# A change to a kernel

A Trainium2 kernel in Tile. Each change is traced through the code before it is run; then its result is given, and at the end why.

## The inputs

From the reference program:

~~~python
D_MODEL = 2048
BATCH = 1
SEQ = 256
DEPTH = 1
DEC_BATCH = 8
DEC_SEQ = 8
PAST_LEN = 2048
PAGE_SIZE = 128
D_SSM = D_MODEL // 2
SSM_GROUP = 16
N_SSM_GROUPS = D_SSM // SSM_GROUP
SSM_STATE = 64
D_CONV = D_MODEL // 2
CONV_WIDTH = 31
D_IN_PROJ = D_SSM + 2 * D_CONV + 2 * D_MODEL
N_EXPERT_GROUPS = 4
EXPERTS_PER_GROUP = 8
N_EXPERTS = N_EXPERT_GROUPS * EXPERTS_PER_GROUP
TOP_K_IN_GROUP = 2
D_EXPERT = D_MODEL // 8
ALPHA = (2 * DEPTH) ** 0.25
BETA = (8 * DEPTH) ** -0.25
LN_EPS = 1e-5
ADA_CHUNKS = 6
kernel_name = "gated_s5_conformer_hmoe_decoder_step"
_first_inputs = setup_inputs
_narrow_inputs = setup_inputs
~~~

The reference program's inputs, by name, type and shape:

~~~text
x_prompt: float32 [1, 256, 2048]
x_sample: float32 [8, 8, 2048]
c_prompt: float32 [1, 2048]
c_sample: float32 [8, 2048]
state_ssm_re: float32 [1, 8, 64, 64]
state_ssm_im: float32 [1, 8, 64, 64]
state_conv: float32 [1, 8, 30, 1024]
w_ada: float32 [1, 2048, 12288]
b_ada: float32 [1, 12288]
w_in: float32 [1, 2048, 7168]
ssm_a_re: float32 [1, 64, 64]
ssm_a_im: float32 [1, 64, 64]
ssm_log_dt: float32 [1, 64]
ssm_b_re: float32 [1, 64, 64, 16]
ssm_b_im: float32 [1, 64, 64, 16]
ssm_c_re: float32 [1, 64, 16, 64]
ssm_c_im: float32 [1, 64, 16, 64]
ssm_d: float32 [1, 1024]
w_s5_val: float32 [1, 1024, 2048]
w_s5_gate: float32 [1, 1024, 2048]
conv_w: float32 [1, 31, 1024]
conv_b: float32 [1, 1024]
conv_ln_g: float32 [1, 1024]
conv_ln_b: float32 [1, 1024]
w_conv_pw: float32 [1, 1024, 2048]
w_out: float32 [1, 2048, 2048]
ln1_g: float32 [1, 2048]
ln1_b: float32 [1, 2048]
moe_w_group: float32 [1, 2048, 4]
moe_b_group: float32 [1, 4]
moe_w_router: float32 [1, 2048, 32]
moe_b_router: float32 [1, 32]
moe_w_up: float32 [1, 32, 2048, 256]
moe_w_gate: float32 [1, 32, 2048, 256]
moe_w_down: float32 [1, 32, 256, 2048]
ln2_g: float32 [1, 2048]
ln2_b: float32 [1, 2048]
~~~

## The kernel

This version passes the check below. Parts that the changes do not touch are left out, as marked.

~~~python
import contextlib
import itertools
import math
import numpy as np
import concourse.bass as bass
import concourse.tile as tile
from concourse import mybir
F32 = mybir.dt.float32
F32R = mybir.dt.float32r
BF = mybir.dt.bfloat16
I32 = mybir.dt.int32
AF = mybir.ActivationFunctionType
OP = mybir.AluOpType
AX = mybir.AxisListType.X
PSUM = bass.MemoryType.PSUM
DRAM = bass.MemoryType.DRAM
D = 2048
KT = D // 128
# ... lines 19 to 21 left out
T = SEQ + NB * TS
# ... lines 23 to 25 left out
G = 64
# ... lines 27 to 31 left out
PW = PS + NB * PB + 2
# ... lines 33 to 58 left out
FINS = ORDER[-2 - 4:-2]
LATE = FINS[-2:]
GROUPS, TILES, RARE = [], [], []
# ... lines 62 to 124 left out
def build(tc, A, O):
    nc = tc.nc
    V, S, GP, PE, SY = nc.vector, nc.scalar, nc.gpsimd, nc.tensor, nc.sync
# ... lines 128 to 142 left out
    def acc():
        return pp.tile([128, 512], F32, name="acc", tag="acc", bufs=4)
# ... lines 145 to 150 left out
    def mm(out, l, r, a, b, skip=True):
        return PE.matmul(out, lhsT=l, rhs=r, start=a, stop=b, skip_group_check=skip)
    tt, ts, stt = V.tensor_tensor, V.tensor_scalar, V.scalar_tensor_tensor
    gt = GP.tensor_tensor
    kc = p0.tile([128, C_N], F32, name="kc")
    S.dma_start(out=kc, in_=A["kc"])
# ... lines 157 to 188 left out
    xt = [pr2.tile([128, D], F32, name=f"xt{i}", tag=("Wa", "Wb", "S")[i]) for i in range(3)]
# ... lines 190 to 196 left out
    S.activation(cN[:, 0:128], cN[:, 0:128], AF.Silu)
    S.activation(cN[:KT, 128:256], cN[:KT, 128:256], AF.Silu)
    ps = tpp()
# ... lines 200 to 205 left out
        S.dma_start(out=bn[:96, :128], in_=A["b_ada"][0].rearrange("(k p) -> k p", p=128))
        ps = tpp()
# ... lines 208 to 234 left out
        ps = pp.tile([128, 512], F32, name="adp", tag="adp", bufs=1)
# ... lines 236 to 257 left out
        tt(tmp, y, y, op=OP.mult)
        tt(tmp, tmp, v, op=OP.mult)
        ts(tmp, tmp, -0.5, 1.5, op0=OP.mult, op1=OP.add)
        tt(y, y, tmp, op=OP.mult)
# ... lines 262 to 264 left out
    def ln0():
        st = stg("st")
        mv = stg("mv")
        for i, (t0, n) in enumerate(TOK):
            for c in range(4):
                V.bn_stats(st[:n, 24 * i + 6 * c:24 * i + 6 * c + 6], xt[i][:n, 512 * c:512 * c + 512])
            V.bn_aggr(mv[:n, 2 * i:2 * i + 2], st[:n, 24 * i:24 * i + 24].rearrange("p (c s) -> p c s", s=6))
            rstd_(mv[:n, 2 * i + 1:2 * i + 2], mv[:n, 16 + i:17 + i], mv[:n, 8 + i:9 + i])
            ts(xt[i][:n], xt[i][:n], mv[:n, 2 * i:2 * i + 1], mv[:n, 8 + i:9 + i], op0=OP.subtract, op1=OP.mult)
            stt(mv[:n, 24 + i:25 + i], mv[:n, 2 * i + 1:2 * i + 2], ALPHA, mv[:n, 8 + i:9 + i],
# ... lines 275 to 282 left out
        ps = tpp()
# ... lines 284 to 300 left out
    def exp_(out, x, a, b, c):
# ... lines 302 to 304 left out
        stt(b, a, -0.693145751953125, x, op0=OP.mult, op1=OP.add)
        stt(b, a, -1.42860682030941723e-6, b, op0=OP.mult, op1=OP.add)
# ... lines 307 to 309 left out
        for f in (720, 120, 24, 6, 2, 1):
            stt(out, out, 1.0 / f, b, op0=OP.add, op1=OP.mult)
        ts(out, out, 1.0, None, op0=OP.add)
        tt(out, out, c.bitcast(F32), op=OP.mult)
    def s5_setup():
# ... lines 315 to 320 left out
        ps = tpp()
# ... lines 322 to 329 left out
        tt(w[4], dt_, are, op=OP.mult)
        exp_(mag, w[4], w[2], w[3], wi)
        tt(phi, dt_, aim, op=OP.mult)
# ... lines 333 to 335 left out
        tt(w[5], phi, ph.bitcast(F32), op=OP.subtract)
# ... lines 337 to 346 left out
        tt(n, a, b, op=OP.add)
# ... lines 348 to 354 left out
        for c in (c1, c2, c3):
            stt(a, n, -c, a, op0=OP.mult, op1=OP.add)
            yield 2200
        tt(a, a, b, op=OP.add)
# ... lines 359 to 362 left out
        stt(n, a, -1.0, a, op0=OP.mult, op1=OP.max)
# ... lines 364 to 373 left out
        tt(den, are, are, op=OP.mult)
        tt(t1, aim, aim, op=OP.mult)
        tt(den, den, t1, op=OP.add)
        V.reciprocal(den, den)
        tt(kre, abr, are, op=OP.mult)
        tt(t1, abi, aim, op=OP.mult)
        tt(kre, kre, t1, op=OP.add)
        tt(kre, kre, den, op=OP.mult)
        tt(kim, abi, are, op=OP.mult)
        tt(t1, abr, aim, op=OP.mult)
        tt(kim, kim, t1, op=OP.subtract)
        tt(kim, kim, den, op=OP.mult)
# ... lines 386 to 392 left out
        tt(bb, bN, kr, op=OP.mult)
        tt(t2, bN, ki, op=OP.mult)
# ... lines 395 to 401 left out
        for h in range(2):
            hs = slice(64 * h, 64 * h + 64)
# ... lines 404 to 406 left out
        for f2 in range(4):
# ... lines 408 to 410 left out
            bh, bl = (pr2.tile([128, 512], F32R, name=n, tag="pd", bufs=2) for n in ("bh", "bl"))
# ... lines 412 to 425 left out
        for r in range(2):
            for f4 in range(2):
# ... lines 428 to 431 left out
                for h in range(2):
                    hs = slice(64 * h, 64 * h + 64)
# ... lines 434 to 440 left out
        ps = tpp()
# ... lines 442 to 451 left out
        ps = tpp()
# ... lines 453 to 467 left out
    def gemm(wv, c0, nk, xh, xl, evac):
# ... lines 469 to 473 left out
        def prod(k0, hi, lo):
            if not pss:
                pss.extend(acc() for _ in range(2))
# ... lines 477 to 486 left out
    class Side:
        def __init__(self, *g):
            self.g, self.debt = list(g), 0.0
        def give(self, ns):
            self.debt += ns
            while self.g and self.debt > 0:
                c = next(self.g[0], None)
                if c is None:
# ... lines 495 to 502 left out
    first = [acc() for _ in range(4)] + [s5p() for _ in range(2)]
# ... lines 504 to 514 left out
        ps = tpp()
# ... lines 516 to 525 left out
    for q in range(4):
        for i, _ in enumerate(ada_set([D + 512 * q, 512 * q])):
# ... lines 528 to 545 left out
    def ev_us(j, ps):
# ... lines 547 to 549 left out
        S.dma_start(out=us_d[j], in_=uf)
        S.copy(uh, ps)
        tt(ul, ps, uh.bitcast(F32), op=OP.subtract)
        for x, part in enumerate((uh, ul)):
            sp_ = GP.dma_start(out=u_d[x, j], in_=part)
        if j == 7:
            with tc.issue_after(sp_.ins):
                for h in range(2):
                    GP.dma_start(out=xT_d[8 * h:8 * h + 8].rearrange("k p t -> p k t"), in_=xnT[h])
                GP.dma_start(out=O["conv_s"][0, :, 0:CW - 1 - TS], in_=A["state_conv"][0, :, TS:CW - 1])
# ... lines 560 to 563 left out
    def ev_ua(j, ps):
# ... lines 565 to 567 left out
        pd = pds[c] = pr2.tile([128, PW], F32, name="pd", tag="pd", bufs=2)
        GP.dma_start(out=pd[:4 * (CW - 1), 32:288].rearrange("p (i c) -> p i c", i=2), in_=sc[:, :, 128 * c:128 * c + 128])
    def ev_ub(j, ps):
# ... lines 571 to 573 left out
        a, pd = uca.pop(c), pds.pop(c)
        tt(a[:, :T], a[:, :T], s[:, :T], op=OP.mult)
        def tail():
            ps_ = pd[:, PS:PS + NB * PB].rearrange("p (b t) -> p b t", b=NB)
            tp = tpp()
            for i in range(2):
                PE.transpose(tp[:, 120 * i:120 * i + 120], pd[:120, 32 + 128 * i:160 + 128 * i], ident[:120, :120])
            S.copy(ps_[:, :, 0:CW - 1], tp[:, :240].rearrange("p (b t) -> p b t", b=NB))
            S.copy(ps_[:, :, CW - 1:], a[:, SEQ:T].rearrange("p (b t) -> p b t", b=NB))
            S.copy(pd[:, CW - 1:PS], a[:, :SEQ])
            GP.memset(pd[:, 0:CW - 1], 0.0)
            GP.memset(pd[:, PW - 2:], 0.0)
            GP.dma_start(out=up_d[c], in_=pd)
# ... lines 587 to 592 left out
    def ev_g(j, ps):
        s = stg("gt")
        S.activation(s[:, :T], ps, AF.Sigmoid)
        S.dma_start(out=gt_d[j - 24], in_=s[:, :T])
    y_hl = {}
    spare = {}
    def s5():
# ... lines 600 to 602 left out
        def load(ft):
            Bs = pr2.tile([128, 4, 2, 128], F32R, name="Bs", tag="Bq", bufs=1)
            us = pa.tile([128, 4, T], F32R, name="us", tag="us")
            for q in range(4):
                rows = slice(32 * q, 32 * q + 32)
# ... lines 608 to 613 left out
        spare["T"] = pr2.tile([128, 1920], F32, name="s5T", tag="T")
        spare["S"] = pr2.tile([128, 2048], F32, name="s5S", tag="S")
# ... lines 616 to 618 left out
        for b in range(4):
# ... lines 620 to 634 left out
            for f in range(2):
# ... lines 636 to 644 left out
                qs = slice(q0 + 4 * f, q0 + 4 * f + 4)
# ... lines 646 to 687 left out
            for f in range(2):
                ft = 2 * b + f
                qs = slice(q0 + 4 * f, q0 + 4 * f + 4)
# ... lines 691 to 712 left out
                stt(yg[:, :T], ur, vT[:, ft:ft + 1], py[:, :T], op0=OP.mult, op1=OP.add)
# ... lines 714 to 717 left out
        for r, (np_, ns_) in enumerate((("re_p", "re_s"), ("im_p", "im_s"))):
# ... lines 719 to 722 left out
            GP.dma_start(out=O[np_][0, 0].rearrange("(q h) p -> q (h p)", h=2), in_=e[:32, :128])
            for i in range(2):
# ... lines 725 to 728 left out
                GP.dma_start(out=O[ns_][0, 4 * i:4 * i + 4].rearrange("b (q h) p -> (b q) (h p)", h=2),
# ... lines 730 to 734 left out
    def conv():
        for c in range(8):
            gt(wide, bc(cwS[:, c, :, :, None], [128, 4, 8, 32]), bc(oneh[:, None, None, :], [128, 4, 8, 32]), op=OP.mult)
            for t0, n, o0, m in ((0, CW - 3 + SEQ, 0, SEQ), (PS, NB * PB - 2, SEQ, NB * TS)):
# ... lines 739 to 744 left out
                for r in range(8):
                    rows = slice(0, 128 if r < 7 else 96)
# ... lines 747 to 754 left out
                S.activation(vf[:, c, o0:o0 + m], ps[:, :m], AF.Identity, bias=vT[:, 8 + c:9 + c])
                yield 2000
    def conv_norm():
        yield 3000
        GP.dma_start(out=O["conv_p"][0, 0], in_=e_d[0:30])
        GP.dma_start(out=O["conv_s"][0, :, CW - 1 - TS:CW - 1], in_=e_d[30:94].rearrange("(b t) c -> b t c", b=NB))
        ps = s5p()
# ... lines 762 to 764 left out
        mu = stg("cmu")[:, :T]
        ts(mu, ps[:, :T], 1.0 / DS, None, op0=OP.mult)
        ps = s5p()
        for c in range(8):
            tt(vf[:, c, :], vf[:, c, :], mu, op=OP.subtract)
# ... lines 770 to 775 left out
        rs = wide.rearrange("p j r x -> p (j r x)")[:, :T]
        ts(va, ps[:, :T], 1.0 / DS, None, op0=OP.mult)
        rstd_(va, tm, rs)
        yield 4500
        for c in range(8):
            v = vf[:, c, :]
            tt(v, v, rs, op=OP.mult)
            S.activation(v, v, AF.Silu, bias=vT[:, 24 + c:25 + c], scale=vT[:, 16 + c:17 + c])
# ... lines 784 to 819 left out
    def ada_g2():
        psg = pp.tile([128, 512], F32, name="adp", tag="adp", bufs=1)
        for k in range(KT + 1):
            raws = []
            for i in range(2):
                raw, c = raw_tile(), 5 * D + 1024 * i
# ... lines 826 to 830 left out
            r = slice(0, 128 if k < KT else 1)
# ... lines 832 to 837 left out
        for b in range(4):
            x, r, o = g2[b % 2], slice(32 * b, 32 * b + 32), 32 * (b + 1 - 2 * (b % 2))
# ... lines 840 to 846 left out
    ada_rest = Side(steps(chain(*[ada_set([p * D + 1024 * i, p * D + 1024 * i + 512])
# ... lines 848 to 902 left out
    w36 = pr2.tile([128, KT, 36], F32, name="w36", tag="pd", bufs=2)
# ... lines 904 to 908 left out
    sums = p0.tile([128, 8], F32, name="sums")
    lg, lb = vT[:, 32:48], vT[:, 48:64]
    bal = p0.tile([128, KT], F32, name="bal")
    def prep():
# ... lines 913 to 925 left out
        ps = tpp()
        mm(ps[:, 0:1], ones, q[:, 0:1], True, True)
        ts(q[:, 1:2], ps[:, 0:1], 1.0 / D, None, op0=OP.mult)
        ts(bt, lb, q[:, 1:2], None, op0=OP.subtract)
        tt(gb, lg, bt, op=OP.mult)
        tt(b2, bt, bt, op=OP.mult)
# ... lines 932 to 940 left out
        V.tensor_copy(sums[:, 0:4], ps[:, 8:12])
# ... lines 942 to 956 left out
        ps = tpp()
# ... lines 958 to 961 left out
    xr, late = {}, []
# ... lines 963 to 972 left out
    def fin_out(j):
# ... lines 974 to 980 left out
        def sums_():
# ... lines 982 to 996 left out
            else:
                late.append(lows)
        later.append(sums_)
        S.activation(g[:, :SEQ], rj[:, :SEQ], AF.Identity, scale=gp[:, j, 0, 0:1])
# ... lines 1001 to 1012 left out
    def ev_out(j, ps):
        x, g1 = xr.pop(j), ada[:, 32 + j, :]
        sm = (lambda a: a[:, SEQ:T].rearrange("p (b t) -> p b t", b=NB))
        stt(r[:, j, :SEQ], ps[:, :SEQ], g1[:, 0:1], x[:, :SEQ], op0=OP.mult, op1=OP.add)
# ... lines 1017 to 1040 left out
    def cut(*shape, parts=128):
# ... lines 1042 to 1047 left out
        elif len(shape) == 3:
            a = a.rearrange("p (a b c) -> p a b c", a=shape[0], b=shape[1])
        return a
    x1tok = [pr1.tile([128, D], F32, name=f"x1tok{i}", tag=("ta", "tb", "tc")[i]) for i in range(3)]
    def x1(i):
        t0, n = TOK[i]
        for k4 in range(4):
            ps = acc()
            ph = slice(0, 128) if i < 2 else slice(64 * (k4 // 2), 64 * (k4 // 2) + 64)
# ... lines 1057 to 1063 left out
            S.activation(x1tok[i][ph, c0:c0 + 512], ps[ph], AF.Identity, bias=xs[ph, 1, i:i + 1],
                         scale=xs[ph, 0, i:i + 1])
# ... lines 1066 to 1074 left out
    S.activation(sums[:, 4:5], sums[:, 3:4], AF.Sqrt)
# ... lines 1076 to 1081 left out
    pst = acc()
# ... lines 1083 to 1088 left out
    c_g, c_gg, c_gb, c_b2 = (sums[:, i:i + 1] for i in range(4))
    mu, va, t1, t2, a1, a2, ez, i1, i2 = (cut(3) for _ in range(9))
    xs = p0.tile([128, 2, 3], F32, name="xs")
    fill("gg")
    ts(mu, s_r, 1.0 / D, None, op0=OP.mult)
    tt(t1, mu, mu, op=OP.mult)
    stt(va, s_r2, 1.0 / D, t1, op0=OP.mult, op1=OP.subtract)
    rstd_(va, t1, a1)
    ts(xs[:, 0, :], a1, ALPHA, None, op0=OP.mult)
    stt(xs[:, 1, :], xs[:, 0, :], -1.0, mu, op0=OP.mult, op1=OP.mult)
    fill("gxgx")
    tt(i1, va, a1, op=OP.mult)
    stt(ez, mu, c_g, s_g, op0=OP.mult, op1=OP.subtract)
    tt(ez, ez, a1, op=OP.mult)
    ts(ez, ez, -1.0 / D, None, op0=OP.mult)
    ts(t1, mu, c_gg, None, op0=OP.mult)
    stt(t1, s_gg, -2.0, t1, op0=OP.mult, op1=OP.add)
    tt(t1, t1, mu, op=OP.mult)
    tt(t1, t1, s_ggr2, op=OP.add)
    tt(t1, t1, a1, op=OP.mult)
    stt(t2, mu, c_gb, s_gb, op0=OP.mult, op1=OP.subtract)
    stt(t1, t2, -2.0, t1, op0=OP.mult, op1=OP.add)
    tt(t1, t1, a1, op=OP.mult)
    ts(t1, t1, c_b2, 1.0 / D, op0=OP.add, op1=OP.mult)
    tt(t2, ez, ez, op=OP.mult)
    tt(va, t1, t2, op=OP.subtract)
# ... lines 1115 to 1118 left out
    tt(pcol, a1, a2, op=OP.mult)
    i2d = tt(i2, va, a2, op=OP.mult)
    ts(val[:, :, 0], mu, -1.0, None, op0=OP.mult)
    V.tensor_copy(val[:, :, 1], i1)
    stt(val[:, :, 2], ez, -1.0, i1, op0=OP.mult, op1=OP.mult)
# ... lines 1124 to 1131 left out
    late[0]()
    psv, psl = acc(), psm[2]
# ... lines 1134 to 1149 left out
    def top1(x, n):
# ... lines 1151 to 1153 left out
        tt(oh, x, bc(mx, [128, 3, n]), op=OP.is_lt)
        stt(oh, oh, 1000.0, pl, op0=OP.mult, op1=OP.add)
        V.tensor_reduce(ix, oh, axis=AX, op=OP.min)
        tt(oh, pl, bc(ix, [128, 3, n]), op=OP.is_equal)
# ... lines 1158 to 1161 left out
    tt(ge, gl, bc(gm, [128, 3, 4]), op=OP.subtract)
# ... lines 1163 to 1167 left out
    stt(es, o1, -BIG, es, op0=OP.mult, op1=OP.add)
    m2, o2 = top1(es, 8)
    e2, dn = cut(3, 1), cut(3, 1)
    tt(e2, m2, m1, op=OP.subtract)
# ... lines 1172 to 1178 left out
    bft = pr2.tile([128, 352], BF, name="bft", tag="pd", bufs=2)
    trib, oneb, ohb = bft[:, 0:128], bft[:, 128:256], bft[:, 256:352].rearrange("p (i e) -> p i e", i=3)
    ohd = tt(ohb, oh[0], oh[1], op=OP.add)
    with tc.issue_after(ohd.ins):
        V.tensor_reduce(gsum, ge, axis=AX, op=OP.add)
        stt(dn, e2, 1.0, gsum, op0=OP.add, op1=OP.mult)
# ... lines 1185 to 1199 left out
    stt(keyr, pc[:, 96:128], 32.0, kr[:, R_31E:R_31E + 32], op0=OP.mult, op1=OP.add)
    stt(c4[:, 1:2], pc[:32, 128:129], 32.0, ei[:32], op0=OP.mult, op1=OP.subtract)
# ... lines 1202 to 1232 left out
        tt(tm2, tmp, oh[c], op=OP.mult)
# ... lines 1234 to 1242 left out
    rso = [pr2.tile([108, T], F32R, name="rso", tag="pd", bufs=2) for h in range(2)]
    def sorted_rows(h):
        ps = acc()
# ... lines 1246 to 1250 left out
    for h, p in enumerate((pos, po2)):
        for i in range(3):
            e, o = h1[:, 1 + 3 * h + i, :], oht[:, i, T * h:T * h + T]
            with tc.issue_after(ohd.ins):
                ts(e, iot, p[0][:, i], None, op0=OP.is_equal)
                ohx = stt(o, iot, p[1][:, i], e, op0=OP.is_equal, op1=OP.add)
# ... lines 1257 to 1267 left out
    XS = pm.tile([128, KT, 2 * T + 32], F32, name="XS")
# ... lines 1269 to 1274 left out
    def after(ins):
        return tc.issue_after(ins.ins) if ins is not None else contextlib.nullcontext()
    def loads():
        for rk in ORDER[:-2]:
# ... lines 1279 to 1316 left out
        tt(grp, slot, lane, op=OP.subtract)
# ... lines 1318 to 1332 left out
    for c in range(4):
        tv = [x.rearrange("p (f kk) -> p kk f", kk=4) for x in parts_of[c][:5]]
        for h in range(2):
            for kk in range(4):
                ps = acc()
# ... lines 1338 to 1341 left out
            g = 2 * c + h
            if g == 0:
                lanes()
            if g > 1:
                table(g - 2)
            if 0 < g < 7:
                places(g - 1)
    by_hand2.__exit__(None, None, None)
    V.tensor_copy(wl, pq[:, NT:3 * NT])
    V.tensor_copy(tid, pq[:, :NT])
    by_hand.__exit__(None, None, None)
    close(cmr2)
    cm2, pm2 = pool(name="pm2", bufs=1, side="right", reuse_waits="tile")
    free += [pm2.tile([128, 2048], F32, name=f"ring{NL + i}") for i in range(NR)]
    S1, S2, SEL = ke[:, E_S1:E_S1 + 32], ke[:, E_S2:E_S2 + 64], ke[:, E_SEL:E_SEL + 64]
    A1 = [pm2.tile([128, 128], F32, name=f"A1_{i}") for i in range(2)]
    for a in A1:
        GP.memset(a, 0.0)
    iota1 = p0.tile([128, T], F32, name="iota1", tag="sdb")
    GP.iota(iota1, pattern=[[1, T]], base=1, channel_multiplier=0, allow_small_or_imprecise_dtypes=True)
    hots = [pm2.tile([128, SEQ + 192], F32R, name=f"hot{i}") for i in range(2)]
    for x in hots:
        for c in (SEQ, SEQ + 128):
            GP.tensor_scalar(x[:, c:c + 64], iota1[:, :64], 0.0, None, op0=OP.mult)
    cla, clb = p0.tile([128, 256], F32R, name="cls", tag="sp"), p0.tile([128, 161], F32, name="clu", tag="cwT")
    hots = [(hots[0], cla[:, :128]), (hots[1], cla[:, 128:])]
    oc, u = clb[:, 33:].rearrange("p (j c) -> p j c", j=4), clb[:, :33]
    th = p0.tile([128, 33], F32, name="th", tag="bT")
    GP.iota(th, pattern=[[TS, 33]], base=SEQ + 1 - TS, channel_multiplier=0, allow_small_or_imprecise_dtypes=True)
    GP.memset(th[:, 0:1], 0.0)
    plo = p0.tile([128, 2, 256], F32R, name="plo", tag="h0")
    tidg = p0.tile([128, len(PACKS)], F32, name="tidg")
    wu = p0.tile([128, NT], F32, name="wu")
    tt(wu, wl[:, :NT], wl[:, NT:], op=OP.mult)
    todo = []
    def tick(n=1):
        for _ in range(min(n, len(todo))):
            todo.pop(0)[1]()
    def drain(kind):
        while any(k == kind for k, _ in todo):
            tick()
    def operands(t, xg):
        _, ng, g0, _ = TILES[t]
        for g in range(ng):
            eng = (V, S)[g % 2]
            with after(state.get(g % 2)):
                off = eng.value_load(tab[0:1, g0 + g:g0 + g + 1], min_val=0, max_val=2 * T)
            state[g % 2] = (V.tensor_copy if g % 2 == 0 else S.copy)(xg[:, :, 32 * g:32 * g + 32],
                                                                     XS[:, :, bass.ds(off, 32)])
        return xg
    def beside(n):
        return x1tok[2][:, 1024:1024 + n]
    def up(t, ps, xg, k, w):
        ng = TILES[t][1]
        ksn = 4 // ng
        for g in range(ng):
            q = (k % ksn) * ng + g
            mm(ps[32 * q:32 * q + 32, :], xg[:, k, 32 * g:32 * g + 32], w, k < ksn, k >= KT - ksn)
    HS, HB = 20, 300
    def soon(rk):
        return tc.high_priority(offset=HB) if HB and ORDER.index(rk) >= HS else contextlib.nullcontext()
    def stage_a(tl, n):
        x = []
        for t in tl:
            rk, ng, _, _ = TILES[t]
            if rk in LATE:
                xg = late[t]["xg"]
            elif ng == 2:
                xg = operands(t, beside(64 * KT).rearrange("p (k l) -> p k l", k=KT))
            else:
                if ng == 4:
                    drain("b")
                xg = operands(t, pm2.tile([128, KT, 32 * ng], F32, name="xg", tag=f"xg{ng}", bufs=2 if ng == 1 else 1))
            x.append((t, s5p("up") if ng == 2 else tpp("up"), xg))
        if tl and rk == FINS[-3]:
            before_late()
        for k in range(KT):
            for t, ps, xg in x:
                with soon(rk):
                    up(t, ps, xg, k, wts[rk][k // 4][1][:, k % 4])
# ... lines 1422 to 1428 stand in the diff
        hot, cl = hots[0]
        for c, m, c1 in ((0, SEQ, 0), (SEQ, 64, SEQ + 64)):
            GP.tensor_scalar(hot[:n, c1:c1 + m], iota1[:n, c:c + m], tids[:n], None, op0=OP.is_equal)
        return hot, classes(tids, n, cl)
    def classes(tids, n, cl):
        GP.tensor_scalar(u[:n], th[:n], tids[:n], None, op0=OP.is_le)
        gt(oc[:n], u[:n, None, :32].to_broadcast([n, 4, 32]), u[:n, None, 1:].to_broadcast([n, 4, 32]), op=OP.subtract)
        ps = acc()
        mm(ps[:, :n], oc[:n].rearrange("p j c -> p (j c)"), ident[:n, :n], True, True)
        S.copy(cl[:, :n], ps[:, :n])
        return cl
    def rows_of(b):
        return slice(64 * (b // 2), 64 * (b // 2) + 64)
    def gates(cl, gz):
        gp = acc()
        for b in range(4):
            j = rows_of(b)
            mm(gp[32 * b:32 * b + 32, :], cl[j, :32].bitcast(F32), g2[b % 2][j, :].bitcast(F32), True, True)
        S.copy(gz, gp)
    hi5, lo5, z5 = *(x.rearrange("p a n -> p (a n)") for x in (phi, plo)), beside(512)
    def gate(b, zs, cl):
        z, r = zs[b]
        j, ps = rows_of(b), acc()
        x, y = cl[j, :r.stop - r.start], g2[b % 2][j, :]
        mm(ps[r, :], *((x.bitcast(F32), y.bitcast(F32)) if r.start else (x, y)), True, True)
        tt(z[r, :], z[r, :], ps[r, :], op=OP.mult)
    def halves(b, zs):
        z, r = zs[b]
        S.copy(hi5[r, :], z[r, :])
        tt(lo5[r, :], z[r, :], hi5[r, :].bitcast(F32), op=OP.subtract)
    def parts(o, r, rows, start=True, stop=True):
        mm(o, rows[r], hi5[r, :], start, False)
        mm(o, rows[r], lo5[r, :], False, stop)
    def prompt(b, zs, hot, i):
        o = acc()
        parts(o, zs[b][1], hot[:, 128 * i:128 * i + 128])
        x = x1tok[i][:, 512 * b:512 * b + 512]
        tt(x, x, o, op=OP.add)
    def sample(b, zs, hot, so):
        h = b // 2
        one = zs[b][1] != zs[(b + 2) % 4][1]
        if one or not h:
            so[0] = acc()
        parts(so[0], zs[b][1], hot[:, SEQ + 64 - 64 * h:SEQ + 192 - 64 * h], one or h == 0, one or h == 1)
        if one or h:
            x = x1tok[2][:, 512 * (b % 2):512 * (b % 2) + 512]
            tt(x, x, so[0], op=OP.add)
    def spread(zs, hot, cl):
        so, bs = [None], [0, 2, 1, 3]
        def add(b, b1):
            for i in range(2):
                prompt(b, zs, hot, i)
            sample(b, zs, hot, so)
            if b1:
                halves(b1, zs)
        def begin():
            gate(0, zs, cl)
            halves(0, zs)
        f = [begin]
        for b, b1 in zip(bs, bs[1:] + [None]):
            if b1:
                f += [lambda b1=b1: gate(b1, zs, cl)]
            f += [lambda b=b, b1=b1: add(b, b1)]
        return f
    pk, AFF, GRD, NL2 = {}, 4, 18, 21
    FT = 5
    FL = 8
    ZB = 6
    SA, SB = 4, 1
    fins, fx, late, lt = {}, [], {}, {}
    mv2 = pm2.tile([128, 3, 16], F32, name="mv2")
    def before_fin(t):
        hot, cl = masks(tid[:, t:t + 1], 128)
        gz = beside(1024)[:, 512:]
        gates(cl, gz)
        if not fx:
            fx.append(pm2.tile([128, D], F32, name="fx", tag="xg4", bufs=1))
            fx.append(pm2.tile([128, 2, 128], F32R, name="hx", tag="a4", bufs=1))
        hx = fx[1]
        GP.tensor_scalar(hx.rearrange("p a s -> p (a s)"), iota1[:, :256], 0.0, None, op0=OP.mult)
        for c in range(4):
            r, h = slice(32 * c, 32 * c + 32), c // 2
            GP.tensor_copy(hx[r, c % 2, 64 * h:64 * h + 64], hot[r, SEQ + 64:SEQ + 128].bitcast(F32))
        fins[t] = hot, hx, gz
    def put(o, lhs, r=slice(0, 128), start=True):
# ... lines 1514 to 1516 left out
    def tok(i, c):
        return x1tok[i][:, 512 * c:512 * c + 512]
    def adds(t, i, c):
        hot, hx, _ = fins[t]
        r = slice(32 * c, 32 * c + 32)
        lhs, r = (hot[r, 128 * i:128 * i + 128], r) if i < 2 else (hx[:, c, :], slice(0, 128))
        o = put(acc(), lhs, r)
        if TILES[t][0] == FINS[-3]:
            stt(tok(i, c), o, 1.0, tok(i, c), op0=OP.mult, op1=OP.add, accum_out=mv2[:, i, c:c + 1])
        else:
            tt(tok(i, c), tok(i, c), o, op=OP.add)
    def scale(t, pd):
        tt(z5, pd, fins[t][2], op=OP.mult)
        S.copy(hi5, z5)
        tt(lo5, z5, hi5, op=OP.subtract)
    def tile_of(rk):
        return next(t for t, x in enumerate(TILES) if x[0] == rk)
    def fin_steps(t, pd):
        if TILES[t][0] == FINS[-3]:
            scale_ = lambda: scale(t, pd)
            return [scale_] + last_norm(t)
        nxt = tile_of(FINS[FINS.index(TILES[t][0]) + 1])
        add = [lambda i=i, c=c: adds(t, i, c) for i in (2, 0, 1) for c in range(2 if i == 2 else 4)]
        return [lambda: scale(t, pd), *add[:2], lambda: before_fin(nxt), *add[2:]]
    def stage_b(t, ps, rare=None):
        rk, ng, g0, _ = TILES[t]
        sg = pm2.tile([128, FE], F32, name="sg", tag="sg", bufs=1)
        aT = pm2.tile([128, 2, 32 * ng], F32, name="aT", tag="aT", bufs=2)
        m_, nq = 32 * ng, 4 // ng
        last, s0, kind, end = True, 0, "b", rk == LATE[-1] and not rare
        if rk in FINS and not rare:
            if rk not in LATE:
                tick(99)
        elif rare:
            hot, cl = masks(tid[:, t:t + 1], 128)
            zs = [(beside(1024)[:, 512 * (c % ng):512 * (c % ng) + 512], slice(m_ * (c // ng), m_ * (c // ng) + m_))
                  for c in range(4)]
        elif ng == 4:
            hot, cl = masks(tid[:, t:t + 1], 128)
            z = pm2.tile([128, D], F32, name="zb", tag="xg4", bufs=1)
            zs = [(z[:, 512 * c:512 * c + 512], slice(0, 128)) for c in range(4)]
        else:
            pi, s0, last = PACK[t]
            kind = "z"
            GP.tensor_copy(tidg[s0:s0 + m_, pi:pi + 1], tid[s0:s0 + m_, t:t + 1])
            if last:
                hot, cl = masks(tidg[:, pi:pi + 1], s0 + m_)
        pq = pp.tile([128, 512], F32, name="pq", tag="adp", bufs=1)
        pt = pq[:, 256:]
        w_ = wl[:, t:t + 1]
        if ng < 4:
            part = pm2.tile([128, 2 * FE], F32, name="part", tag="part", bufs=1)
            with soon(rk):
                S.mul(part, ps, wl[:, NT + t:NT + t + 1])
        tick(SB)
        if ng == 4:
            a = pm2.tile([128, FE], F32, name="a4", tag="a4", bufs=1)
            S.activation(sg, ps[:, FE:], AF.Silu, scale=wl[:, NT + t:NT + t + 1])
            stt(a, ps[:, :FE], wu[:, t:t + 1], sg, op0=OP.mult, op1=OP.mult)
            for j in range(2):
                mm(pt[:, 128 * j:128 * j + 128], a[:, 128 * j:128 * j + 128], ident, True, True)
            V.tensor_copy(aT, pt.rearrange("p (j l) -> p j l", j=2))
        elif ng == 2:
            a = pm2.tile([128, FE], F32, name="a2", tag="a4", bufs=1)
            pv = part.rearrange("p (u j f) -> p u j f", u=2, j=2)
            for j in range(2):
                mm(pq[64 * j:64 * j + 64, :FE], S2, pv[:, :, j, :], True, True)
            S.activation(sg[:, :128], pq[:, 128:256], AF.Silu)
            stt(a[:, :128], pq[:, :128], w_, sg[:, :128], op0=OP.mult, op1=OP.mult)
            mm(pt[:, :128], a[:, :128], ident, True, True)
            V.tensor_copy(aT, pt[:, :128].rearrange("p (j l) -> p j l", j=2))
        else:
            a = A1[t % 2]
            pv = part.rearrange("p (u j f) -> p u j f", u=2, j=4)
            with soon(rk):
                for j in range(4):
                    mm(pq[32 * j:32 * j + 32, :128], S1, pv[:, :, 2 * (j % 2) + j // 2, :], True, True)
                if end:
                    ln_a = late_norm(list(late)[0])
                S.activation(sg[:, :64], pq[:, 64:128], AF.Silu)
                if end:
                    S.activation(sums[:, 4:5], sg[:, 0:1], AF.Sqrt, scale=0.0, bias=1.0)
            tick(0 if end else SB)
            with soon(rk):
                for h in range(2):
                    hs = slice(64 * h, 64 * h + 64)
                    stt(a[hs, hs], pq[hs, :64], w_[hs], sg[hs, :64], op0=OP.mult, op1=OP.mult)
                mm(pt[:, :64], a, SEL, True, True)
                V.tensor_copy(aT, pt[:, :64].rearrange("p (j l) -> p j l", j=2))
        tick(0 if end else SB)
        def down(pd, nb, j, wd):
            if ng == 4:
                for g in range(4):
                    mm(pd[32 * g:32 * g + 32], aT[:, j, 32 * g:32 * g + 32], wd[:, 512 * nb:512 * nb + 512],
                       j == 0, j == 1)
            else:
                for q in range(nq):
                    c = 512 * (q * ng + nb)
                    mm(pd[m_ * q:m_ * q + m_], aT[:, j, :], wd[:, c:c + 512], j == 0, j == 1)
        if rare:
            pds = [s5p("pd") for nb in range(ng)]
            for j in range(2):
                wd = rare(4 + j)
                for nb, pd in enumerate(pds):
                    down(pd, nb, j, wd)
# ... lines 1622 to 1641 stand in the diff
            todo.extend(("f", fn) for fn in fin_steps(t, pd))
            return
        else:
            if kind == "z":
                if s0 == 0:
                    pk["z"] = {}
                    for c in (0, 2, 1, 3):
                        while len([1 for k, _ in todo if k == "z"]) > (4 if c in (0, 2) and ZB == 6 else 0):
                            tick()
                        pk["z"][c] = pm2.tile([128, 512], F32, name="z", tag="z", bufs=ZB)
                zs = [(pk["z"][c], slice(0, s0 + m_)) for c in range(4)]
            for nb in range(ng):
                pd = s5p("pd")
                with soon(rk):
                    for j in range(2):
                        down(pd, nb, j, wts[rk][4 + j][0])
                for q in range(nq):
                    S.copy(zs[q * ng + nb][0][s0:s0 + m_], pd[m_ * q:m_ * q + m_])
        if last:
            todo.extend((kind, fn) for fn in spread(zs, hot, cl))
    xs_ = XS.rearrange("p k t -> p (k t)")
    l2 = []
    ls, tl_ = xs_[:, :D], xs_[:, D:D + 512]
    ys = O["y_s"].rearrange("b s d -> (b s) d")
    def before_late():
        GP.tensor_copy(fx[0][:, 768:896].rearrange("p (c l) -> p c l", c=4),
                       bc(ke[:, None, E_S1:E_S1 + 32], [128, 4, 32]))
        for n, rk in enumerate(LATE):
            t = tile_of(rk)
            xg = pm2.tile([128, KT, 32], F32, name="xg", tag="z", bufs=ZB)
            o = D + 512 + 1024 * n
            f = fx[0][:, 256 + 256 * n:512 + 256 * n]
            late[t] = dict(xg=operands(t, xg), x=xs_[:, o:o + 512], gz=xs_[:, o + 512:o + 1024],
                           one=f[:, :128].rearrange("p (i l) -> p i l", i=4), row=f[:, 128:160], eq=f[:, 160:192],
                           st=f[:, 192:208], idx=f[:, 208:210].bitcast(I32), f=f[:, 210:214])
        def row(t):
            L = late[t]
            ps = acc()
            mm(ps[:, :32], bc(tid[:, t:t + 1], [128, 128]), ident[:, :32], True, True)
            S.copy(L["row"], ps[:, :32])
            for i in range(4):
                GP.tensor_scalar(L["one"][:, i], L["row"], ke[:, E_TK + i:E_TK + i + 1], None, op0=OP.is_equal)
        def places_(t):
            L, td = late[t], tid[:, t:t + 1]
            f = L["f"]
            ts(f[:, 0:1], td, 0.0, ke[:, E_RW + 1:E_RW + 2], op0=OP.is_equal, op1=OP.mult)
            if t == a:
                ts(L["eq"], late[b]["row"], td, None, op0=OP.is_equal)
                V.tensor_reduce(f[:, 1:2], L["eq"], axis=AX, op=OP.max)
                stt(f[:, 0:1], f[:, 1:2], 65536.0, f[:, 0:1], op0=OP.mult, op1=OP.add)
            stt(f[:, 0:1], td, 4.0, f[:, 0:1], op0=OP.mult, op1=OP.add)
            tt(f[:, 0:1], f[:, 0:1], ke[:, E_RW:E_RW + 1], op=OP.add)
            V.tensor_copy(L["idx"][:, 0:1], f[:, 0:1])
            ts(f[:, 1:2], f[:, 0:1], 4.0 * SEQ, 32768.0, op0=OP.is_lt, op1=OP.mult)
            stt(f[:, 1:2], f[:, 0:1], -4.0 * SEQ, f[:, 1:2], op0=OP.add, op1=OP.add)
            V.tensor_copy(L["idx"][:, 1:2], f[:, 1:2])
        def late_gates(t):
            hots.reverse()
            gates(classes(tid[:, t:t + 1], 128, hots[0][1]), late[t]["gz"])
        a, b = late
        steps = [lambda f=f, t=t: f(t) for t in (b, a) for f in (row, late_gates, places_)]
        def quarters(i):
            ps = acc()
            for k in range(4):
                for c in range(4):
                    j = 16 * i + 4 * c + k
                    mm(ps[32 * c:32 * c + 32, 128 * k:128 * k + 128], bc(cols[:, j:j + 1], [128, 32]), ident, True, True)
            S.copy(quarter(i), ps)
        def shares(i):
            for h in range(2):
                r = slice(64 * h, 64 * h + 64)
                S.copy(ls[r, 1024 * i:1024 * i + 1024], l2[i][r, 1024 * h:1024 * h + 1024])
        steps += [lambda i=i, f=f: f(i) for f in (shares, quarters) for i in range(2)]
        todo.extend(("l", fn) for fn in steps)
    cols = ke[:, E_N:E_N + 32]
    def quarter(i):
        return fx[0][:, 928 + 512 * i:1440 + 512 * i]
    def norm2():
        rows = ke[:32, E_N + 32:E_N + 160]
        for i, nm in enumerate(("ln2_g", "ln2_b")):
            GP.dma_start(out=rows[16 * i:16 * i + 16], in_=A[nm].rearrange("o (k p) -> (o k) p", p=128))
        def columns():
            ps = acc()
            PE.transpose(ps[:, :32], rows, ident[:32, :32])
            S.copy(cols, ps[:, :32])
        def wide(i, c):
            ps = acc()
            for k in range(4):
                j = 16 * i + 4 * c + k
                mm(ps[:, 128 * k:128 * k + 128], bc(cols[:, j:j + 1], [128, 128]), ident, True, True)
            S.copy(l2[i][:, 512 * c:512 * c + 512], ps)
        todo.append(("l", columns))
        todo.extend(("l", lambda i=i, c=c: wide(i, c)) for i in range(2) for c in range(4))
    def gather(t):
        ps = acc()
        for i in range(4):
            for c in range(4) if i < 2 else (2 * i - 4, 2 * i - 3):
                v = slice(512 * (c if i < 2 else c % 2), 512 * (c if i < 2 else c % 2) + 512)
                mm(ps[32 * c:32 * c + 32, :], late[t]["one"][:, i], x1tok[min(i, 2)][:, v], i == 0, i == c // 2 + 2)
        S.copy(late[t]["x"], ps)
    def small(st):
        return [st[..., j:j + 1] for j in range(8, 13)]
    def total(i, x, out):
        if i == 2:
            ps = acc()
            for h in range(2):
# ... lines 1748 to 1755 stand in the diff
            for h in range(2):
                SY.dma_start(out=ys[:, 1024 * h + 512 * c:1024 * h + 512 * c + 512], in_=y[64 * h:64 * h + 64])
    def root(st):
        _, va, tmp, _, _ = small(st)
# ... lines 1760 to 1774 stand in the diff
            n = 4 if i < 2 else 2
            mu, va, tmp, rs, nb = small(mv2[:, i, :])
            y, v = tok(i, c), slice(512 * c, 512 * c + 512)
            g, b = (l2[0][:, v], l2[1][:, v]) if i < 2 else (ls[:, v], ls[:, 1024 + 512 * c:1536 + 512 * c])
            if op == "A":
                adds(t, i, c)
            elif op == "M":
                total(i, mv2[:, i, 0:n], mu)
                ts(mu, mu, -1.0 / D, None, op0=OP.mult)
            elif op == "Q":
                S.activation(tl_, y, AF.Square, bias=mu, accum_out=mv2[:, i, 4 + c:5 + c])
            elif op == "V":
                total(i, mv2[:, i, 4:4 + n], va)
# ... lines 1788 to 1820 stand in the diff
        mu, va, tmp, rs, nb = small(st)
        tl = L["gz"] if t == list(late)[1] else tl_
        ps = acc()
        def mean():
            mm(ps[:, 0:1], same, st[:, 0:1], True, True)
            ts(mu, ps[:, 0:1], -1.0 / D, None, op0=OP.mult)
            S.activation(pm2.tile([128, 512], F32, name="sq", tag="z", bufs=ZB), x, AF.Square, bias=mu, accum_out=st[:, 1:2])
            stt(tl, x, mu, quarter(0), op0=OP.add, op1=OP.mult)
        def variance():
            mm(ps[:, 1:2], same, st[:, 1:2], True, True)
            ts(va, ps[:, 1:2], 1.0 / D, EPS, op0=OP.mult, op1=OP.add)
            root(st)
        def last():
# ... lines 1834 to 1842 stand in the diff
            if i in put_:
                tc.declare_no_dep(ins, put_[i], reason="rows of other tokens")
            put_[i] = ins
    put_ = {}
    def affine(cs):
        for c in cs:
            pg, pb = acc(), acc()
            for k in range(4):
                for ps, col in ((pg, vT[:, 32 + 4 * c + k:33 + 4 * c + k]), (pb, bal[:, 4 * c + k:4 * c + k + 1])):
                    mm(ps[:, 128 * k:128 * k + 128], bc(col, [128, 128]), ident, True, True)
            for i in range(3):
                ph = slice(0, 128) if i < 2 else slice(64 * (c // 2), 64 * (c // 2) + 64)
                c0 = 512 * (c if i < 2 else c % 2)
                x = x1tok[i][ph, c0:c0 + 512]
                tt(x, x, pg[ph], op=OP.mult)
                tt(x, x, pb[ph], op=OP.add)
    def release(rk, lo, hi):
        free.extend(w for w, _ in wts[rk][lo:hi])
        prefetch()
    held = []
    DF = 4
    prefetch()
    def when(i, thr, engines):
        _, cnt = nc.values_load_multi_w_load_instructions(
            tab[0:1, i:i + 1], engines=[e.engine for e in engines], min_val=0, max_val=T)
        state.clear()
        return tc.If(cnt[0] > thr)
    def rare():
        eng = (PE, V, S, GP, SY)
        with when(192, 0, eng):
            for t in RARE:
                rk = TILES[t][0]
                with when(160 + rk, TILES[t][3], eng):
                    e = SY.value_load(tab[0:1, 128 + rk:129 + rk], min_val=0, max_val=NE - 1)
                    def chunk(c):
                        return fetch(e, c, pm2.tile([128, D], F32, name="wx", tag="xg4", bufs=1))
                    ng = TILES[t][1]
                    xg = operands(t, beside(32 * ng * KT).rearrange("p (k l) -> p k l", k=KT))
                    ps = tpp("up")
                    for c in range(4):
                        w = chunk(c)
                        for k in range(4 * c, 4 * c + 4):
                            up(t, ps, xg, k, w[:, k % 4])
                    stage_b(t, ps, chunk)
                    tick(99)
                state.clear()
        state.clear()
    for n, rk in enumerate(ORDER[:-2]):
        tl = [t for t, x in enumerate(TILES) if x[0] == rk and t not in RARE]
        if n == GRD:
            tick(99)
            rare()
        if n == AFF:
            affine(range(4))
        if rk == FINS[0]:
            before_fin(tl[0])
        if n == NE - 3:
            by_hand3 = tc.manual_schedule(engines={e.engine for e in (PE, S, V, GP)})
            by_hand3.__enter__()
            S.activation(sums[:, 4:5], mv2[:, 0, 11:12], AF.Silu, scale=0.0, bias=0.0)
        for t, ps in zip(tl, stage_a(tl, 16 if rk == FINS[0] else 0 if rk in FINS else SA if len(tl) == 1 else 0)):
            stage_b(t, ps)
        if n == NL2:
            l2.extend(w for w, _ in wts[rk][:2])
            norm2()
        if n < NE - 3:
            release(rk, len(l2) if n == NL2 else 0, 4)
            if TILES[tl[0]][1] < DF:
                while held:
                    release(held.pop(0), 4, 6)
                release(rk, 4, 6)
            else:
# ... lines 1915 to 1924 stand in the diff
    while opened:
        close(opened[-1])
_OUTS = [("y_p", (1, SEQ, D)), ("y_s", (NB, TS, D)), ("re_p", (1, 1, G, P)), ("im_p", (1, 1, G, P)),
         ("conv_p", (1, 1, CW - 1, DS)), ("re_s", (1, NB, G, P)), ("im_s", (1, NB, G, P)),
         ("conv_s", (1, NB, CW - 1, DS))]
_INS = ["x_prompt", "x_sample", "c_prompt", "c_sample", "state_ssm_re", "state_ssm_im", "state_conv",
        "w_ada", "b_ada", "w_in", "ssm_a_re", "ssm_a_im", "ssm_log_dt", "ssm_b_re", "ssm_b_im", "ssm_c_re",
        "ssm_c_im", "ssm_d", "w_s5_val", "w_s5_gate", "conv_w", "conv_b", "conv_ln_g", "conv_ln_b", "w_conv_pw",
        "w_out", "ln1_g", "ln1_b", "moe_w_group", "moe_b_group", "moe_w_router", "moe_b_router", "moe_w_up",
        "moe_w_gate", "moe_w_down", "ln2_g", "ln2_b"]
def kernel(**inputs):
    import concourse.bacc as bacc
    from concourse.bass_utils import run_bass_kernel_spmd
    nc = bacc.Bacc("TRN2", target_bir_lowering=False, num_devices=1)
    arrays = {f"in_{n}": np.ascontiguousarray(inputs[n]) for n in _INS}
    arrays.update(zip(("in_kc", "in_kr", "in_ke"), constants()))
    A = {n[3:]: nc.dram_tensor(n, a.shape, mybir.dt.from_np(a.dtype), kind="ExternalInput").ap()
         for n, a in arrays.items()}
    O = {n: nc.dram_tensor(f"out_{n}", s, F32, kind="ExternalOutput").ap() for n, s in _OUTS}
    with tile.TileContext(nc, schedule_with_timeline_sim=True) as tc:
        build(tc, A, O)
    r = run_bass_kernel_spmd(nc, [arrays], core_ids=[0])
    return tuple(r.results[0][f"out_{n}"] for n, _ in _OUTS)
~~~

## The check

Each version is built for the chip and then run in the instruction-level simulator with its race detector on. The run must end, and the outputs must be finite and agree with the reference within bounds. A version can fail by a data race, a semaphore race, a deadlock, NaN or inf, wrong values, a read of memory that it has not written, or a refusal by the build. The simulator fills memory that was never written with NaN and refuses most reads of bytes that still belong to an earlier tile. Tile gives a tile its slot at its first write; tiles of one tag take their slots in the order in which the code first writes them, while other ready work may be reordered; a deadlock over slots is found when the kernel is built.

## Change 1, to the kernel above

~~~diff
--- before.py
+++ after.py
@@ -1422,7 +1422,7 @@
             if rk not in FINS:
                 tick((k + 1) * n // KT - k * n // KT)
             elif k % 4 == 3:
-                tick(FT if rk not in LATE else FL if rk == LATE[0] else (6, 5, 3, 2)[k // 4])
+                tick(FT if rk not in LATE else FL if rk == LATE[0] else (4, 2, 0, 0)[k // 4])
         return [ps for _, ps, _ in x]
     def masks(tids, n):
         hots.reverse()
@@ -1622,20 +1622,28 @@
             for nb, pd in enumerate(pds):
                 S.copy(beside(1024)[:, 512 * nb:512 * nb + 512], pd)
         elif rk in FINS:
-            if rk == LATE[-1]:
-                ln_a[0]()
-                tick(2)
-                ln_a[1]()
-                tick(2)
             pd = s5p("pd")
             with soon(rk):
                 for j in range(2):
                     down(pd, 0, j, wts[rk][4 + j][0])
                 if rk == LATE[-1]:
+                    pass_on()
+                    ln_a[0]()
+                    tick(1)
+                    ln_a[1]()
+                    tick(2)
+                    late_add(t, pd)
+                    ln_b = late_norm(t)
+                    ln_b[0]()
                     ln_a[2]()
+                    tick(1)
+                    ln_b[1]()
+                    tick(2)
+                    ln_b[2]()
                     tick(99)
                     for x in outs:
                         out(*x)
+                    return
                 if rk in LATE:
                     late_add(t, pd)
                     return
@@ -1748,8 +1756,11 @@
                 mm(ps[64 * h:64 * h + 64, 0:2], S2, x[:, 0:2], True, True)
             x = ps[:, 0:2]
         V.tensor_reduce(out, x, axis=AX, op=OP.add)
+    def own(i, c):
+        o = D + 512 + 2048 + 512 * (4 * i + c)
+        return xs_[:, o:o + 512]
     def out(i, c):
-        y, v = tok(i, c), slice(512 * c, 512 * c + 512)
+        y, v = own(i, c), slice(512 * c, 512 * c + 512)
         if i < 2:
             SY.dma_start(out=O["y_p"][0, 128 * i:128 * i + 128, v], in_=y)
         else:
@@ -1760,15 +1771,11 @@
         S.activation(tmp, va, AF.Sqrt)
     def factor(st):
         mu, va, tmp, rs, nb = small(st)
-        if st is not mv2:
-            nb = None
         V.reciprocal(rs, tmp)
         tt(tmp, rs, rs, op=OP.mult)
         tt(tmp, tmp, va, op=OP.mult)
         ts(tmp, tmp, -0.5, 1.5, op0=OP.mult, op1=OP.add)
         tt(rs, rs, tmp, op=OP.mult)
-        if nb is not None:
-            tt(nb, mu, rs, op=OP.mult)
     outs = []
     def last_norm(t):
         def step(op, i, c):
@@ -1788,33 +1795,31 @@
                 ts(va, va, 1.0 / D, EPS, op0=OP.mult, op1=OP.add)
             elif op == "R":
                 root(mv2)
+            elif op == "F":
                 factor(mv2)
             elif op == "X":
                 for x in late:
                     gather(x)
-            elif op == "N":
-                S.activation(y, y, AF.Identity, bias=nb, scale=rs)
-            elif op in "Gg":
-                (tt if op == "G" else gt)(y, y, g, op=OP.mult)
-            elif op in "Bb":
-                (gt if op == "B" else tt)(y, y, b, op=OP.add)
+            elif op == "T":
+                stt(own(i, c), y, mu, g, op0=OP.add, op1=OP.mult)
+            elif op == "O":
+                stt(own(i, c), own(i, c), rs, b, op0=OP.mult, op1=OP.add)
                 outs.append((i, c))
-        seq = ("A20 A21 A00 A01 M2 A02 A03 Q20 Q21 M0 A10 A11 Q00 Q01 A12 A13 X Q02 Q03 M1 "
-               "Q10 Q11 Q12 Q13 V2 V0 V1 R N20 G20 B20 N21 G21 B21 N00 G00 B00 N01 G01 B01 N10 G10 b10 N11 G11 b11 "
-               "N02 G02 B02 N12 G12 b12 N03 G03 B03 N13 G13 b13")
+        seq = ("A20 A21 A00 A01 M2 A02 A03 Q20 Q21 M0 A10 A11 Q00 Q01 A12 A13 V2 X Q02 T20 Q03 T21 M1 Q10 T00 Q11 T01 "
+               "Q12 T02 Q13 T03 V0 V1 R T10 T11 T12 F O20 O21 T13 O00 O10 O01 O11 O02 O12 O03 O13")
         return [lambda x=x: step(x[0], int((x + "0")[1]), int((x + "00")[2])) for x in seq.split()]
     def late_add(t, pd):
         L = late[t]
         z, x, st = L["gz"], L["x"], L["st"]
         tt(z, pd, z, op=OP.mult)
         stt(x, z, 1.0, x, op0=OP.mult, op1=OP.add, accum_out=st[:, 0:1])
+    def pass_on():
         a, b = late
-        if t == a:
-            ps = acc()
-            for c in range(4):
-                r = slice(32 * c, 32 * c + 32)
-                mm(ps[r, :], L["eq"][r], z[r], True, True)
-            tt(late[b]["x"], late[b]["x"], ps, op=OP.add)
+        ps = acc()
+        for c in range(4):
+            r = slice(32 * c, 32 * c + 32)
+            mm(ps[r, :], late[a]["eq"][r], late[a]["gz"][r], True, True)
+        tt(late[b]["x"], late[b]["x"], ps, op=OP.add)
     def late_norm(t):
         L, same = late[t], fx[0][:, 768:896]
         x, st = L["x"], L["st"]
@@ -1834,9 +1839,8 @@
             factor(st)
             stt(x, tl, rs, quarter(1), op0=OP.mult, op1=OP.add)
         return [mean, variance, last]
-    def late_out(t):
-        for o, i in ((O["y_s"].rearrange("b t (c n) -> (b t c) n", c=4), 1),
-                     (O["y_p"].rearrange("o t (c n) -> (o t c) n", c=4), 0)):
+    def late_out(o, i):
+        for t in late:
             ins = GP.indirect_dma_start(
                 out=o, out_offset=bass.IndirectOffsetOnAxis(ap=late[t]["idx"][:, i:i + 1], axis=0),
                 in_=late[t]["x"], in_offset=None, bounds_check=o.shape[0] - 1, oob_is_err=False).ins
@@ -1915,10 +1919,8 @@
                 held.append(rk)
                 if len(held) > 1:
                     release(held.pop(0), 4, 6)
-    for f in late_norm(tl[0]):
-        f()
-    for t in late:
-        late_out(t)
+    late_out(O["y_s"].rearrange("b t (c n) -> (b t c) n", c=4), 1)
+    late_out(O["y_p"].rearrange("o t (c n) -> (o t c) n", c=4), 0)
     by_hand3.__exit__(None, None, None)
     for c in (cmm, cm2, cmr1):
         close(c)
~~~

### Trace

1. Hunks in order.
- H1: `tick` counts inside `stage_a` for `LATE[-1]` fall from (6,5,3,2) to (4,2,0,0).
- H2: in `stage_b` for `LATE[-1]`, the `ln_a` steps move after `down`. New there are `pass_on()`, `late_add(t, pd)`, `late_norm(t)` as `ln_b`, three more ticks and a `return`. Touched: the tags "acc" (bufs 4) and "z" (bufs 6), and the tile `pd`.
- H3: new `own(i, c)`, a 512-column slice of `xs_` (the tile `XS`); `out` stores from it instead of `tok`.
- H4: `factor` no longer writes `nb`.
- H5: `last_norm` gets ops F, T, O in place of N, G, B and a new sequence. The transfer from a to b leaves `late_add` and becomes `pass_on`.
- H6: `late_out(o, i)` loops over tiles for one output.
- H7: the final `late_norm` goes; `late_out` is called for `y_s`, then `y_p`.

2. Are the queued steps traced before their readers (H1, H5)? The new sequence holds 49 ops; with `scale_` the queue gets 50 entries at `stage_b` of `FINS[-3]`.
- `stage_a` of `LATE[0]` pops 4×8 = 32: scale and ops 1 to 31, ending at "T03". "X" is op 18, so `gather` writes both `late[..]["x"]` before the first `late_add`.
- `stage_b` of `LATE[0]` pops 3 (`tick(SB)` three times): V0, V1, R.
- `stage_a` of `LATE[1]` pops 4+2: T10, T11, T12, F, O20, O21.
- `stage_b` of `LATE[1]` pops 1 (T13). Then `tick(1)`, `tick(2)`, `tick(1)`, `tick(2)` pop O00 to O12, and `tick(99)` pops O03 and O13.
The total is 32+3+6+1+6+2 = 50. The "l" steps of `before_late` (10 entries, pushed in `stage_a` of `FINS[-3]`) are cleared by the `tick(99)` in its `stage_b`, so `ls`, `quarter`, `eq` and `gz` are written earlier. `outs` holds 10 pairs before `out(*x)` runs.

3. Internal order of the sequence. M2 follows A20, A21; Q20, Q21 precede V2; T20 follows M2. M0 follows A03; T00 to T03 follow M0; V0 follows Q03. M1 follows A13; V1 follows Q13; T1c follow M1. R follows V2, V0, V1, and F follows R. Each O follows F and its own T: O13 is last, T13 sits before O00. The sum columns `4 + c` and columns 8 to 11 of `mv2` are written in every partition before they are read.

4. Arithmetic. Old: (y·rs + mu·rs)·g + b, with mu already negated by `-1.0 / D`. New: T gives (y + mu)·g, O gives that·rs + b. The two agree. `factor(mv2)` acts on [128,3,1] columns as before, and `nb` has no reader left once N is gone. `tok` now stays unnormalised, and `gather` read it before N in the old order too.

5. Bounds of `own`. The offset is 2048+512+2048 = 4608 plus 512·(4i+c). For (0,0) it is 4608. For (1,3) it is 8192..8704. For (2,1) it is 9216..9728. `T = SEQ + NB * TS` = 256+64 = 320, so `XS` has 16×(640+32) = 10752 columns, and 9728 fits. The other users end lower: `ls` 0..2048, `tl_` 2048..2560, `late` x and gz 2560..4608. No ranges overlap, and no SBUF is added.

6. Does `own` overwrite `XS` data still to be read? `XS` is read by `operands` through a dynamic slice. In `stage_a`, the operands of `FINS[-3]` are traced first, then `before_late` traces the operands of both late tiles into "z" tiles. After that `xg = late[t]["xg"]` is used, and `rare()` ran at n = 18. The T ops are traced one or two ranks later, so every reader precedes them. Odd groups use `S.copy`, but late tiles have 32 lanes, g = 0, which puts the copy on VectorE, the engine of T. The reads and writes name one tile, so Tile draws the dependency. Each `own(i, c)` is written whole by T before O and the DMA read it.

7. Operand legality. T and O are VectorE `scalar_tensor_tensor` with two SBUF tensors and an SBUF pointer scalar, all starting at partition 0. The Trainium skill, "VectorE: DVE Perf Modes", says the back end refuses inputs with differing start partitions; these are equal. All dtypes are fp32, and PSUM is not involved.

8. `pass_on`. It reads `late[a]["eq"]` and `late[a]["gz"]`, which `late_add(a)` turned into pd·gate one rank earlier. Could `late_norm(a)` clobber it first? For a, `tl` is `tl_`, since `L["gz"]` is used only for `list(late)[1]`, and `ln_a[0]` now comes after `pass_on` anyway. The four matmuls use `start=True` on rows 0, 32, 64, 96 with outputs on the matching quadrants of one bank. Is that a row-tile collision? The Trainium skill, "PSUM — Partial Sum Buffer", ties the measured collision to one bank and one quadrant. Each `ps[r, :]` here is its own quadrant, and zero regions are per quadrant, so none clears another's bits. `late[b]["x"]` gets the transfer before `late_add(t, pd)` takes its sum into `st[:, 0:1]`, as required.

9. Shared `tl_`. Q ops write `tl_` as scrap on ScalarE, and Q13 is op 30. `ln_a[0]` writes `tl_` two ranks of tracing later and `ln_a[2]` reads it, with only O ops, a's own `ln_a[1]` and b's steps in between. For b, `tl` is its own `gz`: `late_add` reads z into x, then `mean` overwrites it on VectorE, and `last` reads it.

10. "acc" slots, bufs 4. `ln_a`'s `ps` is created early but first written in `ln_a[0]`, after `pass_on`'s tile. The first writes run `pass_on`, `ln_a`, `ln_b`. The remaining ticks are O ops, which take no PSUM. At most three are live, and `pass_on`'s is released after one add. Each `ps` takes two start matmuls on columns 0 and 1; neither accumulates, and column 0 is read before column 1 is written.

11. "z" slots, bufs 6. The two late `xg` tiles are finished once their `up` matmuls end, which precede `down`. The two `sq` tiles are written once each. Earlier pack tiles were drained by `tick(99)`. No cycle forms. `ln_b` now sits inside `soon(rk)`, which changes priority only. The rules of `manual_schedule` are not in the printed lines; trace order has every producer before its consumer.

12. Output stores. `out` writes all rows of `y_p` and `y_s` from SP, then indirect scatters overwrite the late tokens' rows. All `out` calls are still traced before `late_out`. The new order is s(a), s(b), p(a), p(b). `put_` is keyed by `i`, so `declare_no_dep` joins the same pairs as before, s(b) with s(a) and p(b) with p(a). Both scatters keep their write-after-write edge on the plain stores. `places_` pushes a's duplicate tokens out of bounds through `65536.0`, so the pair's rows are disjoint. `late[t]["x"]` is final after `ln_a[2]` and `ln_b[2]`.

13. Weighing. No step reached a failure. The riskiest new access is T writing `own` into `XS` at 4608..9728. It is closed by the size 10752 and by `before_late()` tracing the last `operands` reads earlier. A residual risk lies in the unprinted scheduling and release lines. The forecast is a pass.

Verdict before the run: it passes the check (chance of passing: 82 in 100).

### Result

The version read memory that it had not written, or went out of bounds.

~~~text
RuntimeError: Attempt to read data for sbuf tensor mv2_10788 (id: 1163) accessed memory that's potentially conflicting with
  - y_hi_1772 (line 617, 
~~~

## Trying a fix

The message names a read of `mv2` whose bytes still belong to `y_hi_1772`; the number 617 stands with `y_hi`, and the text is cut there. Column 11 is `rs`. `S.activation(sums[:, 4:5], mv2[:, 0, 11:12], AF.Silu, scale=0.0, bias=0.0)` reads it at `n == NE - 3`, likely the turn of `LATE[-1]`, before its `stage_a`. By then 32 + 3 entries are popped: `scale_` and 34 ops, ending at R. In the old sequence R, op 28, also ran `factor(mv2)`. The change moves that to F, op 38, so `rs` is unwritten. The read needs a column written by R: `tmp`, column 10, which `root` writes with the Sqrt. It keeps the Silu behind that Sqrt and leaves the new order of F alone. No printed O reads `rs` before F.

~~~diff
--- before.py
+++ after.py
@@ -1904,5 +1904,5 @@
             by_hand3 = tc.manual_schedule(engines={e.engine for e in (PE, S, V, GP)})
             by_hand3.__enter__()
-            S.activation(sums[:, 4:5], mv2[:, 0, 11:12], AF.Silu, scale=0.0, bias=0.0)
+            S.activation(sums[:, 4:5], mv2[:, 0, 10:11], AF.Silu, scale=0.0, bias=0.0)
         for t, ps in zip(tl, stage_a(tl, 16 if rk == FINS[0] else 0 if rk in FINS else SA if len(tl) == 1 else 0)):
             stage_b(t, ps)
~~~

R is entry 35, the last one popped before the Silu line, and its Sqrt writes column 10 of all three blocks, so the read finds written bytes. `factor` overwrites `tmp` only later, which adds one write-after-read wait on VectorE and no cycle. No space or slot changes. A second fault in the reordered tail, in `pass_on` or the scatters, could still have been hidden, but none appears in the printed lines. Chance of passing: 88 in 100.

The patched version passed the check.

The run confirms the cause: with column 10 read instead of 11 the check passes, and no second fault shows (the patched version was not run on a chip). It cures the read and gives up no part of the change. Column 9, `va`, is written by then too, but reading it would give the Silu no data dependency on the Sqrt. The place of the activation rested on left-out lines; the two results bear it out.

## Why change 1 failed

The check's rule decides: most reads of bytes that still belong to an earlier tile are refused, and `scale=0.0` does not excuse this float32 one. In the passing kernel R ran `factor` as queue entry 29, inside the 32 ticks of `stage_a` for `LATE[0]`, so `rs` was written in time. By the code only the checker objects: the result lands in `sums[:, 4:5]`, which no printed line reads (chip not run).

The trace in hindsight. Step 3 went wrong: "columns 8 to 11 of `mv2` are written in every partition before they are read." It checked only readers inside the op sequence. No step visited the unchanged line in the rank loop that reads `mv2[:, 0, 11:12]`. Step 11's "trace order has every producer before its consumer" is false for the same pair: F, which writes `rs`, is traced after that line.

Step 2's counts are right and held the evidence: R is the last entry popped for `LATE[0]`, and F is the fourth popped in `stage_a` of `LATE[1]`. Step 4 looked for leftover readers of `nb` but not of the delayed `rs`.

Step 1's "three more ticks" is two: besides `tick(99)` the branch had two tick calls and now has four. Step 9's "two ranks of tracing later" is one rank. Step 8 left out AWS's statement in the Trainium skill, "PSUM — Partial Sum Buffer", that different row tiles cannot access one bank at once; the passing kernel has those matmuls too.

To carry over. When a change splits or delays a queued step, list every reader of the columns it writes, unchanged lines and `scale=0.0` scrap activations included, and place each against the writer's new position in the tick count.
